# Prompt slots used per expert and block lowered from 28 to 14, with the overflow thresholds moved to match

A Trainium2 kernel in raw Bass, reviewed for correctness before it was run.

## The reference

~~~python
import math
import jax, jax.numpy as jnp
from jax import lax
import numpy as np
D_MODEL = 1024
BATCH = 1
SEQ = 256
DEPTH = 2
DEC_BATCH = 8
DEC_SEQ = 1
PAST_LEN = 2048
PAGE_SIZE = 128
N_AB_LAYERS = (DEPTH + 1) // 2
N_C_LAYERS = DEPTH // 2
CHUNK = 64
GLA_HEADS = 4
GLA_DK = D_MODEL // 2 // GLA_HEADS
GLA_DV = D_MODEL // GLA_HEADS
GLA_KEY = GLA_HEADS * GLA_DK
GLA_VAL = GLA_HEADS * GLA_DV
GLA_RANK = 16
GLA_NORMALIZER = 16.0
SSD_INNER = D_MODEL
SSD_HEADDIM = 64
SSD_HEADS = SSD_INNER // SSD_HEADDIM
SSD_STATE = 128
SSD_GROUPS = 2
SSD_CONV = 4
SSD_CONV_DIM = SSD_INNER + 2 * SSD_GROUPS * SSD_STATE
HG_EXPAND = 128
HG_HEADS = D_MODEL // HG_EXPAND
HG_F = HG_HEADS * HG_EXPAND
HG_I = D_MODEL
HG_DI = HG_I // HG_HEADS
N_EXPERTS = 16
N_GROUPS = 4
EXPERTS_PER_GROUP = N_EXPERTS // N_GROUPS
TOP_K = 2
D_FF_EXPERT = 512
ALPHA = (2 * DEPTH) ** 0.25
BETA = (8 * DEPTH) ** -0.25
EPS = 1e-5
AB_SPLITS = (GLA_KEY, GLA_KEY, GLA_VAL, GLA_VAL, GLA_RANK, SSD_INNER, SSD_CONV_DIM, SSD_HEADS)
AB_IN = sum(AB_SPLITS)
C_SPLITS = (HG_F, HG_F, HG_I, HG_I)
C_IN = sum(C_SPLITS)
kernel_name = 'hybrid_gla_ssd_hgrn2_moe_step'
F32 = jnp.float32
def split_cols(a, sizes):
    offs = np.cumsum(sizes)[:-1].tolist()
    return jnp.split(a, offs, axis=-1)
def heads(a, h):
    return a.reshape(a.shape[:-1] + (h, -1))
def layer_norm(x, w, b):
    xf = x.astype(F32)
    mu = xf.mean(-1, keepdims=True)
    var = jnp.square(xf - mu).mean(-1, keepdims=True)
    return ((xf - mu) * lax.rsqrt(var + EPS) * w + b).astype(x.dtype)
def rms_norm(x, w):
    xf = x.astype(F32)
    return (xf * lax.rsqrt(jnp.mean(xf * xf, -1, keepdims=True) + EPS) * w).astype(x.dtype)
def chunked_gated_linear(q, k, v, g, s0, scalar_decay, out_dtype):
    bsz, L = q.shape[0], q.shape[1]
    C = min(CHUNK, L)
    n = -(-L // C)
    pad = n * C - L
    def prep(a):
        a = jnp.pad(a.astype(F32), [(0, 0), (0, pad)] + [(0, 0)] * (a.ndim - 2))
        a = a.reshape((bsz, n, C) + a.shape[2:])
        return jnp.moveaxis(a, 1, 0)
    qc, kc, vc, gc = prep(q), prep(k), prep(v), prep(g)
    causal = jnp.tril(jnp.ones((C, C), bool))
    def step(S, inp):
        qb, kb, vb, gb = inp
        G = jnp.cumsum(gb, axis=1)
        G_last = G[:, -1]
        if scalar_decay:
            diff = G[:, :, None, :] - G[:, None, :, :]
            decay = jnp.exp(jnp.where(causal[None, :, :, None], diff, -jnp.inf))
            scores = jnp.einsum('bthk,bshk->btsh', qb, kb) * decay
            q_dec = qb * jnp.exp(G)[..., None]
            k_dec = kb * jnp.exp(G_last[:, None] - G)[..., None]
            s_dec = jnp.exp(G_last)[..., None, None]
        else:
            diff = G[:, :, None] - G[:, None, :]
            decay = jnp.exp(jnp.where(causal[None, :, :, None, None], diff, -jnp.inf))
            scores = jnp.einsum('bthk,bshk,btshk->btsh', qb, kb, decay)
            q_dec = qb * jnp.exp(G)
            k_dec = kb * jnp.exp(G_last[:, None] - G)
            s_dec = jnp.exp(G_last)[..., None]
        o = jnp.einsum('btsh,bshv->bthv', scores, vb) + jnp.einsum('bthk,bhkv->bthv', q_dec, S)
        S = S * s_dec + jnp.einsum('bshk,bshv->bhkv', k_dec, vb)
        return S, o
    S, o = lax.scan(step, s0.astype(F32), (qc, kc, vc, gc))
    o = jnp.moveaxis(o, 0, 1).reshape((bsz, n * C) + o.shape[3:])[:, :L]
    return o.astype(out_dtype), S.astype(s0.dtype)
def causal_conv(xbc, buf, w, b):
    L = xbc.shape[1]
    xp = jnp.concatenate([buf.astype(xbc.dtype), xbc], axis=1)
    out = b
    for j in range(SSD_CONV):
        out = out + xp[:, j:j + L] * w[j]
    return jax.nn.silu(out), xp[:, L:]
def ab_mixer(x, s_gla, s_ssd, s_conv, w_in, w_gk2, b_gk2, gla_norm_w, conv_w, conv_b,
             dt_bias, a_log, d_skip, ssd_norm_w, w_out):
    bsz, L, _ = x.shape
    q, k, v, g_out, lr, z, xbc, dt = split_cols(x @ w_in, AB_SPLITS)
    gk = jax.nn.log_sigmoid((lr @ w_gk2 + b_gk2).astype(F32)) / GLA_NORMALIZER
    o_gla, s_gla = chunked_gated_linear(heads(q, GLA_HEADS) * GLA_DK ** -0.5, heads(k, GLA_HEADS),
                                        heads(v, GLA_HEADS), heads(gk, GLA_HEADS), s_gla, False, x.dtype)
    o_gla = (rms_norm(o_gla, gla_norm_w) * jax.nn.silu(heads(g_out, GLA_HEADS))).reshape(bsz, L, GLA_VAL)
    xbc, s_conv = causal_conv(xbc, s_conv, conv_w, conv_b)
    xs, Bm, Cm = split_cols(xbc, (SSD_INNER, SSD_GROUPS * SSD_STATE, SSD_GROUPS * SSD_STATE))
    xs = heads(xs, SSD_HEADS)
    rep = SSD_HEADS // SSD_GROUPS
    Bm = jnp.repeat(heads(Bm, SSD_GROUPS), rep, axis=2)
    Cm = jnp.repeat(heads(Cm, SSD_GROUPS), rep, axis=2)
    dt = jax.nn.softplus(dt.astype(F32) + dt_bias.astype(F32))
    A = -jnp.exp(a_log.astype(F32))
    y, s_ssd = chunked_gated_linear(Cm, Bm * dt[..., None], xs, dt * A, s_ssd, True, x.dtype)
    y = y + d_skip[:, None].astype(y.dtype) * xs
    yz = y.reshape(bsz, L, SSD_INNER) * jax.nn.silu(z)
    yz = rms_norm(heads(yz, SSD_GROUPS), ssd_norm_w.reshape(SSD_GROUPS, -1)).reshape(bsz, L, SSD_INNER)
    out = jnp.concatenate([o_gla, yz], axis=-1) @ w_out
    return out, s_gla, s_ssd, s_conv
def hgrn_mixer(x, s_hg, w_in, lb, norm_w, w_out):
    bsz, L, _ = x.shape
    q, f, i, g = split_cols(x @ w_in, C_SPLITS)
    q = jax.nn.silu(q)
    lb = lb.astype(F32)
    forget = lb + (1.0 - lb) * jax.nn.sigmoid(f.astype(F32))
    o, s_hg = chunked_gated_linear(heads(q, HG_HEADS), heads(1.0 - forget, HG_HEADS), heads(i, HG_HEADS),
                                   heads(jnp.log(forget), HG_HEADS), s_hg, False, x.dtype)
    o = (rms_norm(o, norm_w) * jax.nn.silu(heads(g, HG_HEADS))).reshape(bsz, L, HG_I)
    return o @ w_out, s_hg
def moe(h, router_w, router_bias, w_gate, w_up, w_down):
    bsz, L, D = h.shape
    t = h.reshape(-1, D)
    scores = jax.nn.sigmoid((t @ router_w).astype(F32))
    sel = scores + router_bias.astype(F32)
    grp = lax.top_k(sel.reshape(-1, N_GROUPS, EXPERTS_PER_GROUP), TOP_K)[0].sum(-1)
    best = jnp.argmax(grp, axis=-1)
    in_group = (jnp.arange(N_EXPERTS) // EXPERTS_PER_GROUP)[None, :] == best[:, None]
    _, idx = lax.top_k(jnp.where(in_group, sel, -jnp.inf), TOP_K)
    w = jnp.take_along_axis(scores, idx, axis=-1)
    w = w / w.sum(-1, keepdims=True)
    gates = (jax.nn.one_hot(idx, N_EXPERTS, dtype=F32) * w[..., None]).sum(1)
    y = jnp.zeros(t.shape, F32)
    for e in range(N_EXPERTS):
        he = jax.nn.silu(t @ w_gate[e]) * (t @ w_up[e])
        y = y + gates[:, e:e + 1] * (he @ w_down[e])
    return y.astype(h.dtype).reshape(bsz, L, D)
def trunk(x, st_gla, st_ssd, st_conv, st_hg, p, lbs):
    new_gla, new_ssd, new_conv, new_hg = [], [], [], []
    for layer in range(DEPTH):
        j = layer // 2
        if layer % 2 == 0:
            mix, sg, ss, sc = ab_mixer(x, st_gla[j], st_ssd[j], st_conv[j], p['w_in_ab'][j], p['w_gk2'][j],
                                       p['b_gk2'][j], p['gla_norm_w'][j], p['conv_w'][j], p['conv_b'][j],
                                       p['dt_bias'][j], p['a_log'][j], p['d_skip'][j], p['ssd_norm_w'][j],
                                       p['w_out_ab'][j])
            new_gla.append(sg)
            new_ssd.append(ss)
            new_conv.append(sc)
        else:
            mix, sh = hgrn_mixer(x, st_hg[j], p['w_in_c'][j], lbs[layer], p['hg_norm_w'][j], p['w_out_c'][j])
            new_hg.append(sh)
        x = layer_norm(ALPHA * x + mix, p['ln1_w'][layer], p['ln1_b'][layer])
        ff = moe(x, p['router_w'], p['router_bias'], p['w_gate'][layer], p['w_up'][layer], p['w_down'][layer])
        x = layer_norm(ALPHA * x + ff, p['ln2_w'][layer], p['ln2_b'][layer])
    return x, jnp.stack(new_gla), jnp.stack(new_ssd), jnp.stack(new_conv), jnp.stack(new_hg)
def setup_inputs(seed: int = 0) -> dict:
    key = jax.random.key(seed)
    ks = iter(jax.random.split(key, 40))
    def nrm(shape, scale):
        return jax.random.normal(next(ks), shape, F32) * scale
    ab_off = np.cumsum((0,) + AB_SPLITS)
    ab_scale = np.ones(AB_IN, np.float32)
    ab_scale[ab_off[2]:ab_off[3]] = BETA
    ab_scale[ab_off[6]:ab_off[6] + SSD_INNER] = BETA
    c_off = np.cumsum((0,) + C_SPLITS)
    c_scale = np.ones(C_IN, np.float32)
    c_scale[c_off[2]:c_off[3]] = BETA
    dt0 = jnp.exp(jax.random.uniform(next(ks), (N_AB_LAYERS, SSD_HEADS), F32, math.log(1e-3), math.log(1e-1)))
    dt_bias = dt0 + jnp.log(-jnp.expm1(-dt0))
    a_log = jnp.log(jax.random.uniform(next(ks), (N_AB_LAYERS, SSD_HEADS), F32, 1.0, 16.0))
    return {
        'x_prompt': nrm((BATCH, SEQ, D_MODEL), 1.0),
        'x_sample': nrm((DEC_BATCH, DEC_SEQ, D_MODEL), 1.0),
        'state_gla': nrm((N_AB_LAYERS, DEC_BATCH, GLA_HEADS, GLA_DK, GLA_DV), 1.0),
        'state_ssd': nrm((N_AB_LAYERS, DEC_BATCH, SSD_HEADS, SSD_STATE, SSD_HEADDIM), 0.5),
        'state_conv': nrm((N_AB_LAYERS, DEC_BATCH, SSD_CONV - 1, SSD_CONV_DIM), 1.0),
        'state_hgrn': nrm((N_C_LAYERS, DEC_BATCH, HG_HEADS, HG_EXPAND, HG_DI), 1.0),
        'w_in_ab': nrm((N_AB_LAYERS, D_MODEL, AB_IN), D_MODEL ** -0.5) * jnp.asarray(ab_scale),
        'w_gk2': nrm((N_AB_LAYERS, GLA_RANK, GLA_KEY), GLA_RANK ** -0.5),
        'b_gk2': nrm((N_AB_LAYERS, GLA_KEY), 0.1),
        'gla_norm_w': 1.0 + nrm((N_AB_LAYERS, GLA_DV), 0.02),
        'conv_w': nrm((N_AB_LAYERS, SSD_CONV, SSD_CONV_DIM), SSD_CONV ** -0.5),
        'conv_b': nrm((N_AB_LAYERS, SSD_CONV_DIM), 0.02),
        'dt_bias': dt_bias,
        'a_log': a_log,
        'd_skip': 1.0 + nrm((N_AB_LAYERS, SSD_HEADS), 0.02),
        'ssd_norm_w': 1.0 + nrm((N_AB_LAYERS, SSD_INNER), 0.02),
        'w_out_ab': nrm((N_AB_LAYERS, GLA_VAL + SSD_INNER, D_MODEL), (GLA_VAL + SSD_INNER) ** -0.5 * BETA),
        'w_in_c': nrm((N_C_LAYERS, D_MODEL, C_IN), D_MODEL ** -0.5) * jnp.asarray(c_scale),
        'lower_bounds': nrm((DEPTH, HG_F), 0.1),
        'hg_norm_w': 1.0 + nrm((N_C_LAYERS, HG_DI), 0.02),
        'w_out_c': nrm((N_C_LAYERS, HG_I, D_MODEL), HG_I ** -0.5 * BETA),
        'router_w': nrm((D_MODEL, N_EXPERTS), D_MODEL ** -0.5),
        'router_bias': nrm((N_EXPERTS,), 0.01),
        'w_gate': nrm((DEPTH, N_EXPERTS, D_MODEL, D_FF_EXPERT), D_MODEL ** -0.5),
        'w_up': nrm((DEPTH, N_EXPERTS, D_MODEL, D_FF_EXPERT), D_MODEL ** -0.5),
        'w_down': nrm((DEPTH, N_EXPERTS, D_FF_EXPERT, D_MODEL), D_FF_EXPERT ** -0.5 * BETA),
        'ln1_w': 1.0 + nrm((DEPTH, D_MODEL), 0.02),
        'ln1_b': nrm((DEPTH, D_MODEL), 0.02),
        'ln2_w': 1.0 + nrm((DEPTH, D_MODEL), 0.02),
        'ln2_b': nrm((DEPTH, D_MODEL), 0.02),
    }
def reference(x_prompt, x_sample, state_gla, state_ssd, state_conv, state_hgrn,
              w_in_ab, w_gk2, b_gk2, gla_norm_w, conv_w, conv_b, dt_bias, a_log, d_skip, ssd_norm_w, w_out_ab,
              w_in_c, lower_bounds, hg_norm_w, w_out_c,
              router_w, router_bias, w_gate, w_up, w_down,
              ln1_w, ln1_b, ln2_w, ln2_b):
    p = dict(w_in_ab=w_in_ab, w_gk2=w_gk2, b_gk2=b_gk2, gla_norm_w=gla_norm_w, conv_w=conv_w, conv_b=conv_b,
             dt_bias=dt_bias, a_log=a_log, d_skip=d_skip, ssd_norm_w=ssd_norm_w, w_out_ab=w_out_ab,
             w_in_c=w_in_c, hg_norm_w=hg_norm_w, w_out_c=w_out_c, router_w=router_w, router_bias=router_bias,
             w_gate=w_gate, w_up=w_up, w_down=w_down, ln1_w=ln1_w, ln1_b=ln1_b, ln2_w=ln2_w, ln2_b=ln2_b)
    lbs = jax.nn.softmax(lower_bounds.astype(F32), axis=0)
    lbs = jnp.cumsum(lbs, axis=0) - lbs[0]
    bp = x_prompt.shape[0]
    def zeros_like_state(s):
        return jnp.zeros((s.shape[0], bp) + s.shape[2:], x_prompt.dtype)
    y_prompt, gla_p, ssd_p, conv_p, hg_p = trunk(x_prompt, zeros_like_state(state_gla), zeros_like_state(state_ssd),
                                                 zeros_like_state(state_conv), zeros_like_state(state_hgrn), p, lbs)
    y_sample, gla_s, ssd_s, conv_s, hg_s = trunk(x_sample, state_gla, state_ssd, state_conv, state_hgrn, p, lbs)
    return (y_prompt, y_sample, gla_p, ssd_p, conv_p, hg_p, gla_s, ssd_s, conv_s, hg_s)
_drawn_inputs = setup_inputs
def setup_inputs(seed=0):
    import zlib
    import numpy as np
    out = dict(_drawn_inputs(seed))
    spreads = {}
    factors = {'gla_norm_w': 3.294, 'ssd_norm_w': 3.456, 'hg_norm_w': 3.36}
    for name, (base, spread) in spreads.items():
        noise = np.random.default_rng([zlib.crc32(name.encode()), seed]).standard_normal(out[name].shape)
        drawn = base * np.exp(spread * noise) if base else spread * noise
        out[name] = __import__('jax').numpy.asarray(drawn.astype(out[name].dtype))
    for name, factor in factors.items():
        out[name] = (out[name] * factor).astype(out[name].dtype)
    return out
~~~

## The kernel before

This version passed the check below.

Parts that the change does not touch are left out, as marked.

~~~python
import itertools
from contextlib import ExitStack
import concourse.bass as bass
from concourse import mybir
F32 = mybir.dt.float32
ALU = mybir.AluOpType
ACT = mybir.ActivationFunctionType
AX = mybir.AxisListType.X
P = 128
D = 1024
DC = D // P
NP = 256
NB = 8
T = NP + NB
DEPTH = 2
ALPHA = (2 * DEPTH) ** 0.25
EPS = 1e-5
C = 64
NC = NP // C
CS = 128
NCS = NP // CS
E_N, E_G, E_K, FF = 16, 4, 2, 512
SLOTS = 6
SLOT_W = 4096
HEAD_SCALE = 128 ** -0.5
SSD_HEADS = 16
QUADS = E_N // E_G
SLOT_MARKS = QUADS + 1
ROWS = P // E_G
DCAP = NB // 2
PCAP = ROWS - DCAP
SPREAD_N = P + NB
SCATTER = ((0, 3), (3, 6), (6, 8))
NORM_GLA, NORM_SSD, NORM_HG = 256, 512, 128
BIG = 1.0e30
V_BGK, V_GLAN, V_SSDN, V_LN1W, V_LN1B, V_LN2W, V_LN2B, V_HGN, V_LB = 0, 4, 6, 14, 30, 46, 62, 78, 79
V_N = 95
FORGET0, VAL0, OGATE0 = 8, 16, 24
C_AHEAD = [FORGET0 + h for h in range(8)] + [0, VAL0, 1, VAL0 + 1]
C_PLACE = [3 * h for h in range(8)] + [3 * h + 1 for h in range(8)] + [24 + h for h in range(8)] + [32 + h for h in range(8)]
C_LATER = [c for h in (0, 2, 4) for c in (h + 2, VAL0 + h + 2, OGATE0 + h // 2, h + 3, VAL0 + h + 3)]
C_ORDER = C_AHEAD + C_LATER + [OGATE0 + h for h in range(3, 8)]
C_FEED = (2, 4, 1, 0, 2, 1, 2, 2, 0, 0, 4, 2)
C_POINTS = [12] + [(DC * 12 + sum(C_FEED) * h + at) // DC
                   for h in range(8) for at in (sum(C_FEED[:4]), sum(C_FEED[:7]), sum(C_FEED))]
ROUTER_W = 32
VEC_N = V_N + DC * E_N + E_N + 8
Q0, K0, VV0, G0, Z0, XS0, B0, C0 = 0, 4, 8, 16, 24, 32, 40, 42
AB_CHUNKS = 44
AB_ORDER = [Q0, K0, VV0, VV0 + 1, Q0 + 1, K0 + 1, VV0 + 2, VV0 + 3,
# ... lines 51 to 56 left out
AB_AHEAD, AB_GLA, AB_SSD = 6, 8, 32
HEAD_FEED = (4, 4, 4, 5, 4, 4, 4, 8, 0, 0, 8, 3)
HEAD_POINTS = (sum(HEAD_FEED[:4]), sum(HEAD_FEED[:7]), sum(HEAD_FEED))
AB_POINTS = [AB_GLA] + [(DC * AB_GLA + HEAD_POINTS[2] * h + at) // DC for h in range(4) for at in HEAD_POINTS]
GLA_FILLS = [AB_ORDER[AB_POINTS[k]:AB_POINTS[k + 1]] for k in range(12)]
CONV = [c for fills in GLA_FILLS for c in fills if c >= XS0]
CONV_AT = {(1, "first"): [0], (1, "scores"): [1], (1, "late"): [2], (2, "first"): [3], (2, "scores"): [4], (2, "late"): [5],
           (2, "end"): [6], (3, "first"): [7], (3, "scores"): [8], (3, "late"): [9]}
TANH_AT = {(1, 1): [0], (1, 2): [1, 2], (2, 1): [3], (2, 2): [4, 5], (3, 0): [6], (3, 1): [7], (3, 2): [8, 9]}
SILU_AT = {(2, "first"): [0, 1], (2, "scores"): [2], (2, "end"): [3], (3, "first"): [4, 5], (3, "late"): [6, 7]}
GATED = [c for c in AB_ORDER if G0 <= c < XS0]
# ... lines 68 to 71 left out
def trunk_program(nc, ins, outs):
# ... lines 73 to 75 left out
    v_rows = [nc.dram_tensor(f"v_rows{i}", (nh, NB, dv), F32, kind="Internal").ap() for i, (nh, dv) in enumerate(((4, 256), (8, 128)))]
    g_rows = nc.dram_tensor("g_rows", (2, NCS, 8, CS), F32, kind="Internal").ap()
    eg_rows = nc.dram_tensor("eg_rows", (SSD_HEADS, CS), F32, kind="Internal").ap()
    step_rows = nc.dram_tensor("step_rows", (1, SSD_HEADS, NB), F32, kind="Internal").ap()
    xd_rows = nc.dram_tensor("xd_rows", (2, NB, 512), F32, kind="Internal").ap()
    with ExitStack() as ctx:
        def sb(name, shape, dt=F32):
            return ctx.enter_context(nc.sbuf_tensor(name, shape, dt))
        sems = {}
        def sem(name):
            if name not in sems:
                sems[name] = ctx.enter_context(nc.semaphore(name))
            return sems[name]
        bank = [ctx.enter_context(nc.psum_tensor(f"bank{i}", [P, 512], F32)) for i in range(8)]
# ... lines 90 to 92 left out
        A = A_all[:, 0:AB_CHUNKS * T].rearrange("p (a t) -> p a t", t=T)
        W = sb("W", [P, 10816])
# ... lines 95 to 112 left out
        causal, strict = tri[:, 1:P + 1], tri[:, 0:P]
        iota = sb("iota", [P, ROWS])
        over = sb("over", [P, 1], mybir.dt.int32)
        eps_col = sb("eps_col", [P, 1])
        spread = sb("spread", [P, SLOT_W])
        XB = spread[:, 0:3072].rearrange("p (b n) -> p b n", n=512)
# ... lines 119 to 134 left out
        HALF = NB // 2
# ... lines 136 to 157 left out
        PLACE = [0, 1, 0, 1, 0, 1, 0, 1, 0, 1, 0, 2, 3, 4, 5, 2, 3, 1, 0]
        PLACE += [4, 5, 2, 3, 1, 0, 4, 5, 2, 3, 4, 5]
        NTH = [PLACE[:n + 1].count(PLACE[n]) for n in range(len(PLACE))]
        HALF_W = SLOT_W // 2
        BEFORE = [max([m for m in range(n) if PLACE[m] == PLACE[n]], default=-1) for n in range(len(PLACE))]
        MOE_PAIRS = 3 * E_N
        QUAD_PAIRS = MOE_PAIRS // QUADS
        A_HOMES, SPREAD_HOME, XY_HOME = (6, 7, 8), 9, 10
        REST_HOMES = [[SPREAD_HOME, 7, 4, 5, 2, 3, 1, 0, 6, 8],
                      [6, 2, 3, SPREAD_HOME, 8, 1, 0, 4, 5, 7]]
        FIRST_ORDER = [[7, 0, 1, 2, 3, 4, 5, 6, 8, 9, 10],
                       [0, 1, 2, 7, 3, 4, 5, 6, 8, 9, 10]]
        CYCLE, FIRST = len(REST_HOMES[0]), len(FIRST_ORDER[0])
        FIRST_HOMES = [r[:7] + [XY_HOME] + r[7:] for r in REST_HOMES]
        HOMES = [[f[k] if k < FIRST else r[(k - FIRST) % CYCLE] for k in range(MOE_PAIRS)]
                 for f, r in zip(FIRST_HOMES, REST_HOMES)]
        GROUPS = MOE_PAIRS // 2 + 1
        FILLS = 6
        HALVED = range(FIRST, FIRST + 2)
        FILL_PARTS = [sum(2 if k in HALVED else 1 for k in range(2 * n, 2 * n + 2)) for n in range(GROUPS - 1)] + [2]
        READ_MARKS = MOE_PAIRS // 2 + 2
# ... lines 179 to 226 left out
        NORM_ADDS = {"act": (0, 2, 4, 6), "dve": (3, 5, 7), "pool": (1,)}
# ... lines 228 to 231 left out
        SQUARES = DC + 2 * len(SCATTER)
        BLOCK_PARTS = (slice(0, P), slice(P, T))
# ... lines 234 to 249 left out
        BACK_BANKS = ((0, 1, 2, 3, 6, 7), (2, 3, 6, 4, 2, 3))
# ... lines 251 to 254 left out
        def gathered(eng, affine, i, n):
            eng.wait_ge(sem("gather_ready"), 4 * n + (i + 1))
            for c in (2 * i, 2 * i + 1):
                at = 8 * (n // QUADS) + c
                done = affine(xg[:, c, :, 0:PCAP],
                              gather_bank(i)[:, c % 2 * 8 * PCAP:(c % 2 + 1) * 8 * PCAP].rearrange("p (r s) -> p r s", r=8),
                              cols[:, V_LN1W + at:V_LN1W + at + 1], cols[:, V_LN1B + at:V_LN1B + at + 1])
            done.then_inc(sem(f"xg_copied{i % 2}"), 1)
# ... lines 263 to 267 left out
        def _(sp):
# ... lines 269 to 336 left out
            def fill_over(layer):
                sp.wait_ge(sem("over_known"), layer + 1)
                flag = sp.value_load(over[0:1, 0:1], min_val=0, max_val=1)
                with sp.If(flag > 0):
                    sp.wait_ge(sem("moe_read"), READ_MARKS * (layer + 1))
# ... lines 342 to 397 left out
        SEL = area(10368, 2, E_G, ROWS)
        WS = gkg[:, :, :].rearrange("p a t -> p (a t)")[:, 0:2 * QUADS * P]
        WS_SLOTS = WS.rearrange("p (q b g s) -> p q b g s", q=QUADS, b=2, g=E_G)
        WS2 = W[0:NB, 8256:8256 + 2 * QUADS * P]
        WS2_SLOTS = WS2.rearrange("p (q b g s) -> p q b g s", q=QUADS, b=2, g=E_G)
        xtm = area(0, 2, D)
        xg = area(2048, DC, 2 * E_G, ROWS)
        xacc = area(4096, DC, T)
        Y = area(6208, 2, D)
        PT = area(8256, 2 * QUADS, SPREAD_N)
# ... lines 408 to 433 left out
        SC = area(6144, 2, NP)
        SC_BLOCKS = area(6144, 2 * NC // 2, P)
        ST = W[:, 6656:8704].rearrange("p (i c v) -> p i c v", i=2, c=NC)
        HSQ = area(8704, 512)
        hms = sb("hms", [P, 2, 4])
        READ = area(9248, 256)
# ... lines 440 to 464 left out
        def rows_bank(n):
            return bank[6 if n else 5]
        def v_loads(layer, h):
            return h + 1 if layer == 0 else (4 if h % 2 == 0 else 0) + h // 2 + 1
        def update_out(layer, dv, c):
            return bank[((0, 2) if layer else (0, 1))[c % 2]][:, c // 2 * dv:(c // 2 + 1) * dv]
        def score_bank(layer):
            return bank[4 if layer else 2]
        def read_turned(n, J):
            return bank[{3: 2, 11: 4}.get(n, 6)][:, 256:256 + J * P]
        def x_spread(b):
            return XB[:, b, :] if b < 6 else XB_LATE[:, b - 6, :]
        def slot_ready(eng, n):
            eng.wait_ge(sem(f"slot_filled{PLACE[n]}"), 16 * NTH[n])
        s_E = W[:, 0:2048].rearrange("p (c h t) -> p c h t", c=NCS, h=8)
        s_xdt = area(2048, NCS, 512)
        s_xw = area(3072, NCS, 512)
        s_btm = area(4096, NCS, P)
        s_g0 = area(4352, NCS, P)
        s_S = area(4608, NCS, 512)
        s_eg = area(5632, 512)
        s_yi = area(6144, 512)
        s_xdec = area(6656, 512)
        XB_LATE = area(7168, 2, 512)
        s_read = area(8320, 512)
        s_cz = W[:, 8832:9088]
        s_cz_columns = W[:, 8832:9090].rearrange("p (i x) -> p i x", x=129)[:, :, 0:P:32]
        s_sq = area(9344, 4, T)
        s_tm = area(10400, 4, 16)
        s_w = area(10464, 2, 16)
        s_el = area(10496, 2, 16)
        s_dd = area(10528, 16)
        s_steps = W[:, 10544:10672]
        s_egd = s_steps.rearrange("p (h b) -> p b h", h=SSD_HEADS)
        dtT_rows = A_all[:, AB_CHUNKS * T:(AB_CHUNKS + 3) * T].rearrange("p (a t) -> p a t", t=T)
        dtT = dtT_rows[0:16]
        @block.gpsimd
        def _(pool):
            st = Steps(pool, "pool_steps")
            st.add(pool.memset(ident[:, :], 0.0))
            st.add(pool.memset(ones[:, :], 1.0))
            st.add(pool.memset(mean_ones[:, :], 1.0 / D))
            st.add(pool.memset(tri[:, :], 1.0))
            st.add(pool.memset(eps_col[:, :], EPS))
            st.add(pool.memset(score[:, :, :], 0.5))
            st.add(pool.memset(restart[:, :], 1.0))
            st.add(pool.memset(later[:, :], 1.0))
            for i in range(2):
                st.add(pool.iota(rt[:, 0, i, 0:4].bitcast(mybir.dt.int32), pattern=[[-1, 4]], base=2 + i, channel_multiplier=0))
            st.add(pool.iota(over_iota.bitcast(mybir.dt.int32), pattern=[[1, 64]], base=1, channel_multiplier=0))
            st.settle()
            st.add(pool.tensor_copy(iota[:, 0:PCAP], over_iota[:, 0:PCAP].bitcast(mybir.dt.int32)))
            st.add(pool.memset(iota[:, PCAP:ROWS], -1.0))
            st.add(pool.affine_select(out=ident[:, :], in_=ident[:, :], compare_op=ALU.not_equal, fill=1.0, base=0,
                                      pattern=[[-1, P]], channel_multiplier=1))
            st.add(pool.affine_select(out=tri[:, :], in_=tri[:, :], compare_op=ALU.is_ge, fill=0.0, base=-1,
                                      pattern=[[1, P + 1]], channel_multiplier=-1))
            st.add(pool.memset(restart[:, :].rearrange("p (c t) -> p c t", t=C)[:, :, 0:1], 0.0))
            for i in range(2):
                st.add(pool.tensor_copy(wins[:, 4 * i:4 * i + 4], rt[:, 0, i, 0:4].bitcast(mybir.dt.int32)))
            four = lambda t: t[:, :].rearrange("p (a b) -> p a b", a=4)
            st.add(pool.affine_select(out=four(later), in_=four(later), compare_op=ALU.is_ge, fill=0.0, base=-1,
                                      pattern=[[-1, 4], [1, 4]], channel_multiplier=0))
            st.settle()
            st.add(pool.memset(SC_BLOCKS, 0.0))
            st.add(pool.memset(W[:, 5632:6144], 0.0))
            st.add(pool.memset(dtT_rows[:, :, :], 0.0))
            st.settle()
            pool.sem_inc(sem("consts_made"), 1)
            def store_prompt_state(layer, h, dv, dst_p):
                pool.wait_ge(sem("heads_states_ready"), 4 * layer + h + 1)
                pool.dma_start(dst_p[0, 0, h], ST[:, h % 2, NC - 1, 0:dv]).then_inc(
                    sem(f"heads_prompt_state_stored{h % 2}"), 16)
            def prompt_states_stored(heads):
                for i in range(2):
                    pool.wait_ge(sem(f"heads_prompt_state_stored{i}"), 16 * heads // 2)
            def spread_v(layer, h, dv):
                n = 4 * layer + h
                pool.wait_ge(sem("heads_rows_stored"), 16 * (n + 1))
                if layer == 0 and h >= 1:
                    pool.wait_ge(sem("heads_dec_updated"), 2 * n)
                if layer == 1 and h >= 2:
                    pool.wait_ge(sem("heads_dec_updated"), 2 * (n - 1))
                at = 1024 * v_home(layer, h)
                pool.dma_start(spread[:, at:at + NB * dv],
                               v_rows[layer][h:h + 1].rearrange("o b v -> o (b v)").to_broadcast([P, NB * dv])).then_inc(
                    sem(f"heads_dec_spread{v_home(layer, h)}"), 16)
            def gate_head_gla(h):
                pool.wait_ge(sem("in0_tanh"), GATED.index(G0 + 2 * h + 1) + 1)
                chunk_copied(pool, G0 + 2 * h + 1)
                for j in range(2):
                    t = gate_tanh(G0 + 2 * h + j)
                    st.add(pool.tensor_scalar(t, t, 1.0, glan_half[:, j:j + 1], ALU.add, ALU.mult))
                st.settle()
                for j in range(2):
                    g = A[:, G0 + 2 * h + j, :]
                    st.add(pool.tensor_tensor(g, g, gate_tanh(G0 + 2 * h + j), ALU.mult))
                st.settle()
                pool.wait_ge(sem("heads_out_placed"), h + 1)
                pool.wait_ge(sem("heads_reads_placed"), h + 1)
                for j in range(2):
                    o = A[:, VV0 + 2 * h + j, :]
                    st.add(pool.tensor_tensor(o, o, A[:, G0 + 2 * h + j, :], ALU.mult))
                st.settle()
                pool.sem_inc(sem("heads_gated"), 1)
            def gate_head_hg(h):
                c_copied(pool, OGATE0 + h)
                g = A[:, C_PLACE[OGATE0 + h], :]
                st.run(pool.tensor_scalar(g, g, cols[:, V_HGN:V_HGN + 1], None, ALU.mult))
                pool.wait_ge(sem("heads_out_placed"), 4 + h + 1)
                pool.wait_ge(sem("heads_reads_placed"), 4 + h + 1)
# ... lines 576 to 601 left out
            pool.wait_ge(sem("vectors_loaded"), 32)
            st.run(pool.tensor_scalar(glan_half[:, :], cols[:, V_GLAN:V_GLAN + 2], 0.5, None, ALU.mult))
            pool.dma_start(conv_old, state_conv[0, :, 1:3]).then_inc(sem("conv_stored"), 16)
            pool.wait_ge(sem("dt_steps"), 1)
# ... lines 606 to 669 left out
            def expert_start(layer):
                pool.wait_ge(sem("decode_inputs"), 2 * layer + 1)
                for g in range(E_G):
                    st.add(pool.tensor_copy(xg[:, :, g:2 * E_G:E_G, PCAP:ROWS],
                                            normed_decode.rearrange("p c (b i) -> p c b i", b=2)))
                st.settle()
                pool.sem_inc(sem("decode_inputs"), 1)
            def norm_adds(k, bcol):
                for i, c in enumerate(NORM_ADDS["pool"]):
                    pool.wait_ge(sem("norm_scaled"), DC * k + c + 1)
                    pool.tensor_scalar(xT[:, c, :], xT[:, c, :], cols[:, bcol + c:bcol + c + 1], None, ALU.add
                                       ).then_inc(sem("norm_done_pool"), 1)
                pool.wait_ge(sem("norm_done_pool"), k + 1)
# ... lines 683 to 713 left out
        def _(pe):
# ... lines 715 to 757 left out
            pe.wait_ge(sem("gkz_ready"), 1)
            def gated_heads(layer, nh, dv, qa, ka, va, v_ready, between, fill, tail=lambda: None):
                H0, J = 4 * layer, dv // P
                def turn_v(h):
# ... lines 762 to 889 left out
            for g in range(2):
                BT, CT = A[:, B0 + g, :], A[:, C0 + g, :]
# ... lines 892 to 1004 left out
            def experts(layer):
# ... lines 1006 to 1045 left out
                def gather(q):
                    for i in range(4):
# ... lines 1048 to 1053 left out
                        for c in range(2):
                            for b in range(2):
                                at = (2 * c + b) * E_G * PCAP
                                mm = pe.matmul(gather_bank(i)[:, at:at + E_G * PCAP],
                                               xtm[:, b, (2 * i + c) * P:(2 * i + c + 1) * P],
                                               SEL[:, b, :, 0:PCAP], start=True, stop=True)
                        mm.then_inc(sem("gather_ready"), 1)
                def gate_up(q, i):
                    for half in range(2):
# ... lines 1063 to 1065 left out
                        for part in range(parts):
                            c0 = 4 * half + 4 // parts * part
                            for b in range(2):
# ... lines 1069 to 1073 left out
                                for c in range(c0, c0 + 4 // parts):
                                    if i == 0 and b == 0 and c % 2 == 0:
                                        pe.wait_ge(sem(f"xg_copied{c // 2 % 2}"), 2 * (L0 + q) + c // 4 + 1)
                                    for g in range(E_G):
                                        mm = pe.matmul(out[ROWS * g:ROWS * (g + 1), :], xg[:, c, E_G * b + g, :], w[g][:, c % 4 // 2, c % 2, :],
                                                       start=(c == 0), stop=(c == DC - 1))
                                if b == 0 and half == 1:
# ... lines 1081 to 1087 left out
                def down(q, i):
                    expert_ready(pe, layer, q, 2, i)
                    w = [expert_half(layer, q, 2, i, g) for g in range(E_G)]
                    for b in range(2):
# ... lines 1092 to 1095 left out
                        for f in range(4):
                            for g in range(E_G):
                                mm = pe.matmul(down_bank(i, b)[ROWS * g:ROWS * (g + 1), :].rearrange("p (j n) -> p j n", j=2),
                                               hT[:, b, f * P + ROWS * g:f * P + ROWS * (g + 1)], w[g][:, f],
                                               start=(f == 0), stop=(f == 3))
                        mm.then_inc(sem("moe_read" if b else "block_done"), 1)
                def down_last():
                    q = QUADS - 1
                    w = [expert_half(layer, q, 2, 1, g) for g in range(E_G)]
                    for j in range(2):
                        expert_ready(pe, layer, q, 2, 1, j)
                        for b in range(2):
                            for f in range(4):
                                for g in range(E_G):
                                    mm = pe.matmul(last_bank(j, b)[ROWS * g:ROWS * (g + 1), 0:256],
                                                   hT[:, b, f * P + ROWS * g:f * P + ROWS * (g + 1)], w[g][:, f, j, :],
                                                   start=(f == 0), stop=(f == 3))
                            mm.then_inc(sem("moe_read" if b else "block_done"), 1)
# ... lines 1114 to 1148 left out
                for q in range(QUADS):
                    gate_up(q, 0)
                    if q == 0:
                        turn_weights()
                        flag = pe.value_load(over[0:1, 0:1], min_val=0, max_val=1)
                    if q + 1 == QUADS:
                        pe.wait_ge(sem("norm_ahead"), 4 * layer + 2)
# ... lines 1156 to 1273 left out
        def _(act):
# ... lines 1275 to 1506 left out
            def experts(layer):
# ... lines 1508 to 1562 left out
                act.wait_ge(sem("over_known"), layer + 1)
                flag = act.value_load(over[0:1, 0:1], min_val=0, max_val=1)
                for q in range(QUADS):
                    silu(q, 0)
# ... lines 1567 to 1622 left out
            experts(1)
            norm_part(3, V_LN2B + 8, None)
            stage_end(act, 7)
        @block.vector
        def _(dve):
# ... lines 1628 to 1635 left out
            dve.wait_ge(sem("small_loaded"), 16)
            dve.tensor_scalar(dtT[:, 0, :], bank[5][0:16, 0:T], small[:, 0:1], None, ALU.add).then_inc(sem("small_copied"), 1)
            dve.wait_ge(sem("vectors_loaded"), 32)
            dve.tensor_tensor(lbc[:, 2, :], cols[:, V_LB + 8:V_LB + 16], cols[:, V_LB:V_LB + 8], ALU.subtract
                              ).then_inc(sem("lb_steps"), 1)
            st.add(dve.tensor_scalar(convc[:, :, 24:29], convc[:, :, 24:29], 0.5, None, ALU.mult))
            for h in range(4):
                dve.wait_ge(sem("gk_ready"), h + 1)
                st.add(dve.tensor_scalar(gkz[:, h, :], bank[h][:, 0:T], cols[:, V_BGK + h:V_BGK + h + 1], None, ALU.add))
            st.settle()
            dve.wait_ge(sem("small_copied"), 2)
            dve.sem_inc(sem("gkz_ready"), 1)
            dve.wait_ge(sem("gates_ln"), 1)
            st.run(dve.tensor_scalar(small[:, 2:3], small[:, 2:3], -1.0, None, ALU.mult))
            dve.wait_ge(sem("gates_ln"), 2)
            st.run(dve.tensor_scalar(gkz[:, :, :], gkz[:, :, :], 0.0, 1.0 / 16.0, ALU.min, ALU.mult))
            st.run(dve.scalar_tensor_tensor(gkg[:, :, :], gka[:, :, :], -1.0 / 16.0, gkz[:, :, :], ALU.mult, ALU.add))
            dve.wait_ge(sem("gates_ln"), 3)
            st.run(dve.scalar_tensor_tensor(dtT[:, 0, :], dtT[:, 0, :], 0.0, dtT[:, 1, :], ALU.max, ALU.add))
            st.run(dve.tensor_scalar(dtT[:, 2, :], dtT[:, 0, :], small[:, 2:3], None, ALU.mult))
            for c in range(NCS):
                s = slice(c * CS, (c + 1) * CS)
# ... lines 1658 to 1694 left out
            def gated_heads(layer, nh, dv, qa, ka, ga, oa, scale, q_ready, fill):
# ... lines 1696 to 1717 left out
                def queries(h):
                    st.run(dve.tensor_scalar(query_columns(h), qa(h)[:, NP:T].rearrange("p (i q) -> p i q", i=2), scale, None, ALU.mult))
                    dve.sem_inc(sem("heads_queries"), 1)
                def mask(h):
# ... lines 1722 to 1763 left out
                def scaled(h):
                    dve.wait_ge(sem("heads_roots"), H0 + h + 1)
                    st.add(dve.tensor_scalar(READ[:, 0:dv], bank[3][:, 0:dv], hms[:, h % 2, 2:3], None, ALU.mult))
                    for i in range(2):
                        st.add(dve.tensor_scalar(tokens(layer, dv)[:, i, :], bank[5][:, i * dv:(i + 1) * dv],
                                                 hms[:, h % 2, i:i + 1], None, ALU.mult))
                    st.settle()
                    dve.sem_inc(sem("heads_scaled"), 1)
# ... lines 1772 to 1821 left out
            for g in range(2):
# ... lines 1823 to 1845 left out
                def sums_read(of):
                    dve.wait_ge(sem("ssd_square_sums"), of + 1)
                    st.run(dve.tensor_scalar(gkg[:, of, :], bank[3][:, 0:T], EPS, None, ALU.add))
                    dve.sem_inc(sem("ssd_normed"), 1)
                def distances(pr):
# ... lines 1851 to 1967 left out
            def norm_scale(k, wcol, bcol):
# ... lines 1969 to 1973 left out
                def shift(c):
                    dve.wait_ge(sem("norm_scaled"), DC * k + c + 1)
                    dve.tensor_scalar(xT[:, c, :], xT[:, c, :], cols[:, bcol + c:bcol + c + 1], None, ALU.add
                                      ).then_inc(sem("norm_done_dve"), 1)
                scale(0)
# ... lines 1979 to 1989 left out
            def affine(out, x, w, b):
                return dve.tensor_scalar(out, x, w, b, ALU.mult, ALU.add)
            place = rt[:, 4, 0:2, :]
            def over_rows(a, q):
                return a[:, 0:2, q:E_N:E_G].rearrange("p b (g o) -> p b g o", o=1).to_broadcast([P, 2, E_G, ROWS])
            def one_hot(out, q):
                return dve.tensor_tensor(
                    out, iota[:, :].rearrange("p (b g s) -> p b g s", b=1, g=1).to_broadcast([P, 2, E_G, ROWS]),
                    over_rows(rt[:, 4, :, :], q), ALU.is_equal)
            def route(layer):
                st.add(dve.memset(pairs[:, 1, :].rearrange("p (n x) -> p n x", x=16)[:, :, 0:16:5], 0.0))
                dve.wait_ge(sem("moe_scores"), layer + 1)
                sel, t1, oh = rt[:, 0, :, :], rt[:, 2, :, :], rt[:, 3, :, :]
                mx = rt[:, 5, :, 8:9]
                grp = rt[:, 5, :, 0:4]
                tt(sel, score[:, :, :], rbias[:, :].rearrange("p (o e) -> p o e", o=1).to_broadcast([P, 3, E_N]), ALU.add)
                def each(t, n):
                    return t.rearrange("p n (e o) -> p n e o", o=1).to_broadcast([P, n, 4, 4])
                def other(t, n):
                    return t.rearrange("p n (o j) -> p n o j", o=1).to_broadcast([P, n, 4, 4])
                def turned(t):
                    return t.rearrange("p n e j -> p n j e")
                def table(t, n):
                    return t[:, :].rearrange("p (n e j) -> p n e j", n=1, e=4).to_broadcast([P, n, 4, 4])
                def wins_of(k, n):
                    return wins[:, 4 * k:4 * k + 4].rearrange("p (n e) -> p n e", n=1).to_broadcast([P, n, 4])
                v = rt[:, 0, :, :].rearrange("p b (g i) -> p (b g) i", i=4)
                sums = pairs[:, 0, 0:72].rearrange("p (n x) -> p n x", x=6)
                beats = pairs[:, 1, :].rearrange("p (n e j) -> p n e j", e=4, j=4)
                beats_at = pairs[:, 1, :].rearrange("p (n x) -> p n x", x=16)
                gbeats, gdiff = (rt[:, i, :, :].rearrange("p b (e j) -> p b e j", j=4) for i in (4, 3))
                gw = rt[:, 5, :, 4:8]
                gsel = pairs[:, 0, 96:108]
                chosen_by, chosen = (rt[:, i, :, :].rearrange("p b (g i) -> p (b g) i", i=4) for i in (1, 3))
                at = 0
                for gap in (1, 2, 3):
                    n = 4 - gap
                    st.add(dve.tensor_tensor(sums[:, :, at:at + n], v[:, :, 0:n], v[:, :, gap:4], ALU.add))
                    at += n
                for gap in (1, 2, 3):
                    n = 4 - gap
                    above, below = slice(gap, gap + 5 * (n - 1) + 1, 5), slice(4 * gap, 16, 5)
                    st.add(dve.tensor_tensor(beats_at[:, :, above], v[:, :, 0:n], v[:, :, gap:4], ALU.is_ge))
                    st.add(dve.tensor_tensor(beats_at[:, :, below], v[:, :, gap:4], v[:, :, 0:n], ALU.is_gt))
                dve.wait_ge(st.sem, st.n - 6)
                st.run(dve.tensor_reduce(grp, pairs[:, 0, 0:72].rearrange(
                    "p (b g x) -> p b g x", b=3, g=4), AX, ALU.max))
                st.add(dve.tensor_tensor(gbeats, each(grp, 3), other(grp, 3), ALU.is_ge))
                st.add(dve.tensor_reduce(chosen_by, beats, AX, ALU.add))
                dve.wait_ge(st.sem, st.n - 1)
                st.run(dve.tensor_tensor(gbeats, gbeats, table(later, 3), ALU.mult))
                st.run(dve.tensor_tensor(gdiff, gbeats, turned(gbeats), ALU.subtract))
                st.run(dve.tensor_reduce(gw, gdiff, AX, ALU.add))
                st.run(dve.tensor_tensor(gsel.rearrange("p (b g) -> p b g", b=3), gw, wins_of(1, 3), ALU.is_ge))
                dve.scalar_tensor_tensor(chosen, chosen_by, 1.5, gsel.rearrange("p (n o) -> p n o", o=1).to_broadcast([P, 12, 4]),
                                         ALU.is_ge, ALU.mult).then_inc(sem("moe_chosen"), 1)
                dve.wait_ge(sem("moe_chosen"), layer + 1)
                tt(gate[:, :, :], score[:, :, :], oh, ALU.mult)
                psum = bank[3][:, 0:2 * E_N].rearrange("p (b e) -> p b e", e=E_N)
                dve.wait_ge(sem("moe_places"), 2 * layer + 1)
                st.run(dve.scalar_tensor_tensor(place, psum, 1.0, oh[:, 0:2, :], ALU.add, ALU.mult))
                one_hot(SEL[:, :, :, :], 0).then_inc(sem("moe_slots"), 1)
                st.run(dve.tensor_reduce(mx, gate[:, :, :], AX, ALU.add))
                st.run(dve.reciprocal(mx, mx))
                tt(gate[:, :, :], gate[:, :, :], mx.to_broadcast([P, 3, E_N]), ALU.mult)
                for q in range(1, QUADS):
                    st.add(one_hot(WS_SLOTS[:, q], q))
                dve.wait_ge(sem("moe_places"), 2 * layer + 2)
                st.run(dve.tensor_reduce(mx[:, 0, :], bank[1][:, 0:2 * E_N], AX, ALU.max))
                st.run(dve.tensor_scalar(over[:, :], mx[:, 0, :], PCAP + 0.5, None, ALU.is_gt))
                dve.wait_ge(sem("moe_slots"), SLOT_MARKS * layer + 1)
                dve.sem_inc(sem("moe_slots"), 1)
                dve.sem_inc(sem("over_known"), 1)
                for i in (1, 3):
                    gathered(dve, affine, i, QUADS * layer)
                norm_scale(2 * layer, V_LN1W + 8 * layer, V_LN1B + 8 * layer)
                def over_gates():
                    st.run(dve.tensor_scalar(t1[:, 0:2, :], place, PCAP + 0.5, None, ALU.is_gt))
                    tt(rt[:, 6, 0:2, :], t1[:, 0:2, :], gate[:, 0:2, :], ALU.mult)
                def weigh_decode(b):
                    st.add(dve.tensor_tensor(
                        WS2_SLOTS[:, :, b, :, PCAP:ROWS],
                        ident[0:NB, DCAP * b:DCAP * (b + 1)].rearrange("p (q g i) -> p q g i", q=1, g=1).to_broadcast(
                            [NB, QUADS, E_G, DCAP]),
                        gate[0:NB, 2, :].rearrange("p (g q o) -> p q g o", q=QUADS, o=1).to_broadcast([NB, QUADS, E_G, DCAP]),
                        ALU.mult))
                st.add(dve.memset(WS2, 0.0))
                for q in range(QUADS):
                    st.add(dve.tensor_tensor(WS_SLOTS[:, q], WS_SLOTS[:, q] if q else SEL[:, :, :, :],
                                             over_rows(gate[:, :, :], q), ALU.mult))
                st.settle()
                one_hot(SEL[:, :, :, :], 1).then_inc(sem("moe_slots"), 1)
                for b in range(2):
                    weigh_decode(b)
                st.settle()
                dve.sem_inc(sem("moe_weighted"), 1)
                over_gates()
                st.settle()
            def experts(layer):
                E0 = E_N * layer
                if layer == 0:
                    dve.sem_inc(sem("over_hidden"), 2)
                    dve.sem_inc(sem("over_added"), 2)
                L0 = QUADS * layer
                def hidden(q):
                    for b in range(2):
                        dve.wait_ge(sem("moe_silu"), 2 * (L0 + q) + b + 1)
                        if b:
                            dve.wait_ge(sem("moe_read"), halves_read(layer, q, 1, 1))
                        else:
                            dve.wait_ge(sem("block_done"), block_mark(layer, q, 1))
                        dve.tensor_tensor(hid[:, b, :], hid[:, b, :], up_bank(b)[:, :], ALU.mult).then_inc(sem("moe_hidden"), 1)
                def copies(q):
                    for i in range(2):
                        dve.wait_ge(sem("moe_read"), halves_read(layer, q, 2, i))
                        dve.tensor_copy(Y[:, 1, 512 * i:512 * (i + 1)], down_bank(i, 1)[:, :]).then_inc(sem("y_copied1"), 1)
                def sum_ahead():
                    dve.wait_ge(sem("moe_added"), 12 * (L0 + QUADS - 1))
                    st.run(dve.tensor_tensor(late_sums[:, :, :], xacc[:, 0:4, :], xacc[:, 4:8, :], ALU.add))
                    st.run(dve.tensor_tensor(late_sums[:, 0:2, :], late_sums[:, 0:2, :], late_sums[:, 2:4, :], ALU.add))
                    st.run(dve.tensor_tensor(late_sums[:, 0, :], late_sums[:, 0, :], late_sums[:, 1, :], ALU.add))
                    dve.sem_inc(sem("norm_ahead"), 1)
                    dve.wait_ge(sem("norm_sum"), 4 * layer + 3)
                    st.run(minus_mean())
                def minus_mean():
                    mean = mean_bank(2 * layer + 1)[:, 0:T]
                    return dve.tensor_tensor(xacc[:, :, :], xacc[:, :, :], mean.rearrange(
                        "p (o t) -> p o t", o=1).to_broadcast([P, DC, T]), ALU.subtract)
                def centred_copies():
                    q = QUADS - 1
# ... lines 2120 to 2133 left out
                    dve.wait_ge(sem("norm_ahead"), 4 * layer + 4)
                    dve.tensor_scalar(Y[:, 1, 0:512], down_bank(0, 1)[:, :], row_means[:, 1, 3:4], None, ALU.add).then_inc(
                        sem("y_copied1"), 1)
                def out_read(b, n):
# ... lines 2138 to 2142 left out
                def add_back(q):
                    if q == 0:
                        dve.wait_ge(sem("moe_residual"), layer + 1)
                    for b in range(2):
                        for j, (c0, c1) in enumerate(SCATTER):
# ... lines 2148 to 2152 left out
                            for part, of in ((slice(P * b, P * (b + 1)), slice(0, P)), (slice(NP, T), slice(P, SPREAD_N))):
                                dve.tensor_tensor(xacc[:, c0:c1, part], xacc[:, c0:c1, part], back[:, :, of], ALU.add).then_inc(
                                    sem("moe_added"), 1)
                flag = dve.value_load(over[0:1, 0:1], min_val=0, max_val=1)
                for q in range(QUADS):
                    hidden(q)
# ... lines 2159 to 2209 left out
            for h in range(8):
                dve.wait_ge(sem("in1_copied"), h + 1)
                k, f = A[:, 3 * h + 2, :], A[:, 3 * h + 1, :]
                st.run(dve.tensor_scalar(k, f, -1.0, 1.0, ALU.mult, ALU.add))
                st.run(dve.tensor_scalar(k, k, lbc[:, 1, h:h + 1], None, ALU.mult))
                st.run(dve.tensor_scalar(f, k, -1.0, 1.0, ALU.mult, ALU.add))
            dve.sem_inc(sem("hg_steps"), 1)
            dve.wait_ge(sem("hg_steps"), 2)
            gated_heads(1, 8, 128, lambda h: A[:, 3 * h, :], lambda h: A[:, 3 * h + 2, :], lambda h: A[:, 3 * h + 1, :],
                        lambda h: A[:, C_PLACE[VAL0 + h]:C_PLACE[VAL0 + h] + 1, :], 1.0, lambda h: c_copied(dve, h), lambda h, i: None)
            stage_end(dve, 5)
            fold_router(1)
# ... lines 2222 to 2231 left out
_OUTS = {"y": (128, 8, 264), "gla_p": (1, 1, 4, 128, 256), "ssd_p": (2, 128, 512), "conv_rows": (128, 12, 11),
         "hg_p": (1, 1, 8, 128, 128), "gla_s": (2, 128, 4096), "ssd_s": (2, 128, 4096), "conv_old": (8, 2, 1536),
         "hg_s": (2, 128, 4096)}
def kernel(**inputs):
# ... lines 2236 to 2279 left out
    for name, a in laid.items():
        a = np.ascontiguousarray(a)
        arrays[f"in_{name}"] = a
        ins.append(nc.dram_tensor(f"in_{name}", a.shape, mybir.dt.from_np(a.dtype), kind="ExternalInput").ap())
    for name, shape in _OUTS.items():
        outs.append(nc.dram_tensor(f"out_{name}", shape, F32, kind="ExternalOutput").ap())
# ... lines 2286 to 2290 left out
    ssd_p = o["ssd_p"].reshape(2, P, 8, 64).transpose(0, 2, 1, 3).reshape(1, 1, SSD_HEADS, P, 64)
    conv_s = np.concatenate([o["conv_old"], conv[3:, None, :]], axis=1)[None]
    return (y[None, :NP], y[NP:, None], o["gla_p"], ssd_p, conv[None, None, :3], o["hg_p"],
            states_of(o["gla_s"], NB, 4, 256), states_of(o["ssd_s"], NB, SSD_HEADS, 64), conv_s,
            states_of(o["hg_s"], NB, 8, 128))
~~~

## The change

Each expert has 32 rows per block of 128 prompt tokens, 28 for prompt tokens (PCAP) and 4 for decode tokens. The change lets the fast path use only the first 14 prompt rows: the slot table `iota` holds -1 from column 14 on, so no later place matches a slot. The overflow flag and the overflow gates move to 14.5, so tokens placed 15th or later go through the overflow branch. At an average of 16 tokens per expert and block, that branch runs in both layers while shapes and banks stay as they were.

~~~diff
--- before.py
+++ after.py
@@ -513,9 +513,9 @@
                 st.add(pool.iota(rt[:, 0, i, 0:4].bitcast(mybir.dt.int32), pattern=[[-1, 4]], base=2 + i, channel_multiplier=0))
             st.add(pool.iota(over_iota.bitcast(mybir.dt.int32), pattern=[[1, 64]], base=1, channel_multiplier=0))
             st.settle()
             st.add(pool.tensor_copy(iota[:, 0:PCAP], over_iota[:, 0:PCAP].bitcast(mybir.dt.int32)))
-            st.add(pool.memset(iota[:, PCAP:ROWS], -1.0))
+            st.add(pool.memset(iota[:, 14:ROWS], -1.0))
             st.add(pool.affine_select(out=ident[:, :], in_=ident[:, :], compare_op=ALU.not_equal, fill=1.0, base=0,
                                       pattern=[[-1, P]], channel_multiplier=1))
             st.add(pool.affine_select(out=tri[:, :], in_=tri[:, :], compare_op=ALU.is_ge, fill=0.0, base=-1,
                                       pattern=[[1, P + 1]], channel_multiplier=-1))
@@ -2055,17 +2055,17 @@
                 for q in range(1, QUADS):
                     st.add(one_hot(WS_SLOTS[:, q], q))
                 dve.wait_ge(sem("moe_places"), 2 * layer + 2)
                 st.run(dve.tensor_reduce(mx[:, 0, :], bank[1][:, 0:2 * E_N], AX, ALU.max))
-                st.run(dve.tensor_scalar(over[:, :], mx[:, 0, :], PCAP + 0.5, None, ALU.is_gt))
+                st.run(dve.tensor_scalar(over[:, :], mx[:, 0, :], 14.5, None, ALU.is_gt))
                 dve.wait_ge(sem("moe_slots"), SLOT_MARKS * layer + 1)
                 dve.sem_inc(sem("moe_slots"), 1)
                 dve.sem_inc(sem("over_known"), 1)
                 for i in (1, 3):
                     gathered(dve, affine, i, QUADS * layer)
                 norm_scale(2 * layer, V_LN1W + 8 * layer, V_LN1B + 8 * layer)
                 def over_gates():
-                    st.run(dve.tensor_scalar(t1[:, 0:2, :], place, PCAP + 0.5, None, ALU.is_gt))
+                    st.run(dve.tensor_scalar(t1[:, 0:2, :], place, 14.5, None, ALU.is_gt))
                     tt(rt[:, 6, 0:2, :], t1[:, 0:2, :], gate[:, 0:2, :], ALU.mult)
                 def weigh_decode(b):
                     st.add(dve.tensor_tensor(
                         WS2_SLOTS[:, :, b, :, PCAP:ROWS],
~~~

## The check

The check is the build for the chip, then a run in the instruction-level simulator with its race detector on. The run must end, and the outputs must be finite and agree with the reference within bounds. The ways it can end:

A. it passes
B. a data race: two accesses to the same memory (SBUF, PSUM or DRAM) that nothing orders, a PSUM bank conflict among them
C. a semaphore race: a wait that different increments can meet, or an increment or clear that is not ordered with a wait and can change what the wait sees
D. deadlock or hang: instructions wait on each other for ever, whether the build finds the cycle, the simulator stops, or the run times out
E. NaN or inf turns up in an output or on the way
F. wrong values: finite, but they differ from the reference by more than the check allows
G. a read of memory that was never written or still holds another tile's data, or an access out of bounds
H. the build refuses the kernel: no space, an operand or instruction that the hardware rules do not allow, or a check of the builder such as low-precision accumulation
I. the chip stops the program with an error

## The review, before the run

**Constants.** ROWS = 128 // 4 = 32, DCAP = 4 and PCAP = 28. The copy from `over_iota` puts 1..28 in `iota[:, 0:28]`. The old memset put -1 in columns 28..31, so the two writes were disjoint. The new memset covers columns 14..31.

**Slot table, the riskiest place.** Two Pool instructions now write columns 14..27 on all 128 partitions:
- `st.add(pool.tensor_copy(iota[:, 0:PCAP], ...))`
- `st.add(pool.memset(iota[:, 14:ROWS], -1.0))`

The end value is right only if the memset lands second. Between the two there is no `st.settle()`, no `st.run` and no other wait. The next settle comes after the affine_selects, the `restart` memset and the `wins` copies. It orders both writes before later readers but not against each other.

Program order on Pool is weak cover. The Trainium skill's "GPSIMD Engine Reference" says that completion gates whoever waits on the instruction's semaphore and does not hold back the next Pool instruction. Each core keeps its own partitions, so the silicon may well give -1. A detector that works from semaphore order still sees two unordered writes to the same bytes.

The rest of the kernel suggests that it treats same-engine overlaps this way:
- `restart` is set to 1.0, settled, and only then partly overwritten with 0.0.
- In `route`, `dve.memset(WS2, 0.0)` and the reads of SEL are followed by `st.settle()` before SEL and WS2 are written again. No read-after-write needs that settle.
- The shown code outside PE has no other overlapping pair on one engine without a wait.

**Selection and gates.** `place` is `(psum + 1) * oh`: 0 for a token not chosen, else 1 and up. `one_hot` compares it with `iota`, so places 1..14 get a slot and 15 and up get none. SEL and WS_SLOTS use the same table and agree. `over_gates` uses `place > 14.5`, the exact complement, and `over` uses the same limit on the largest count. No token is dropped or counted twice. Safe.

**Empty slots.** Rows 14..27 gather zeros and become the LN bias after `affine`. They are finite, and their WS weight is zero. Rows with no token already occurred before. Safe.

**Decode rows.** `xg[..., PCAP:ROWS]` and `WS2_SLOTS[..., PCAP:ROWS]` keep 28..31, and `iota` is still -1 there. Safe.

**Overflow branch.** The average count is 128 * 2 / 16 = 16, so a maximum above 14.5 is all but certain in both layers, and `flag` is 1 each time. At a limit of 28 the branch was probably skipped on most inputs. Its fills, conditional increments, and the `over_hidden` and `over_added` counts therefore get real use here. Most of that code is not shown, so a stale count or a slot reused too early cannot be excluded. It would come after the start-up writes.

**Flag ordering.** `over` is written with `st.run`, then `over_known` is raised. SP and ACT wait for `layer + 1`. PE loads it after `turn_weights`. This is unchanged.

**Shapes, space, numerics.** No tensor grows, `iota[:, 14:32]` is in bounds and 4-byte aligned, and no new instruction kind appears. The sum order changes for overflow tokens, in fp32. Safe.

**Least trust:** the overlapping copy and memset on `iota[:, 14:28]`, then the seldom-run overflow branch.

Chances: A 25%, B 59%, C 2%, D 4%, E 1%, F 5%, G 2%, H 1%, I 1%.

Forecast: B

## The result

The version failed with a data race.

~~~text
RaceCondition: Single-core race (core 0)
WRITE(iota) without proper synchronization with prior op WRITE(iota) which is Pool instruction #17, but this WRITE is only synchronized with Pool instructions through #16.
Prior Instruction I-608 :  PL TensorCopy wait:S[pool_steps]>=11 out=[dt.float32@iota_set:[[32, 128], [1, 28]]] in=[dt.int32@W_set+5200:[[10816, 128], [1, 28]]]  update:S[pool_steps]++1
Current Instruction I-609 :  PL Memset out=[dt.float32@iota_set+14:[[32, 128], [1, 18]]] mode=Const constant=3212836864  update:S[pool_steps]++1
~~~

## The repair

A later version passed the same check. Against the failing version:

~~~diff
--- before.py
+++ after.py
@@ -507,19 +507,19 @@
             st.add(pool.memset(tri[:, :], 1.0))
             st.add(pool.memset(eps_col[:, :], EPS))
             st.add(pool.memset(score[:, :, :], 0.5))
             st.add(pool.memset(restart[:, :], 1.0))
             st.add(pool.memset(later[:, :], 1.0))
             for i in range(2):
                 st.add(pool.iota(rt[:, 0, i, 0:4].bitcast(mybir.dt.int32), pattern=[[-1, 4]], base=2 + i, channel_multiplier=0))
             st.add(pool.iota(over_iota.bitcast(mybir.dt.int32), pattern=[[1, 64]], base=1, channel_multiplier=0))
             st.settle()
-            st.add(pool.tensor_copy(iota[:, 0:PCAP], over_iota[:, 0:PCAP].bitcast(mybir.dt.int32)))
+            st.add(pool.tensor_copy(iota[:, 0:14], over_iota[:, 0:14].bitcast(mybir.dt.int32)))
             st.add(pool.memset(iota[:, 14:ROWS], -1.0))
             st.add(pool.affine_select(out=ident[:, :], in_=ident[:, :], compare_op=ALU.not_equal, fill=1.0, base=0,
                                       pattern=[[-1, P]], channel_multiplier=1))
             st.add(pool.affine_select(out=tri[:, :], in_=tri[:, :], compare_op=ALU.is_ge, fill=0.0, base=-1,
                                       pattern=[[1, P + 1]], channel_multiplier=-1))
             st.add(pool.memset(restart[:, :].rearrange("p (c t) -> p c t", t=C)[:, :, 0:1], 0.0))
             for i in range(2):
                 st.add(pool.tensor_copy(wins[:, 4 * i:4 * i + 4], rt[:, 0, i, 0:4].bitcast(mybir.dt.int32)))
             four = lambda t: t[:, :].rearrange("p (a b) -> p a b", a=4)
~~~

## Why

The fault lies in two adjacent Pool writes to `iota`. The copy still ended at PCAP, and the memset now started at 14:

- `st.add(pool.tensor_copy(iota[:, 0:PCAP], over_iota[:, 0:PCAP].bitcast(mybir.dt.int32)))`
- `st.add(pool.memset(iota[:, 14:ROWS], -1.0))`

With ROWS = 32 and PCAP = 28, the copy writes columns 0 to 27 and the memset writes columns 14 to 31. They share columns 14 to 27 on all 128 partitions. Before the change both slices used the same bound, PCAP, so they met at column 28 without overlapping and needed no order.

The tool message matches this. The prior instruction has `out=[dt.float32@iota_set:[[32, 128], [1, 28]]]`. The current one has `out=[dt.float32@iota_set+14:[[32, 128], [1, 18]]]` with constant 3212836864, which is the bit pattern of -1.0.

The copy carries `wait:S[pool_steps]>=11`. That is the `st.settle()` above it, which covers eight memsets, two `rt` iotas and the `over_iota` iota, eleven steps in all. The copy itself is the twelfth step. The memset carries no wait, so nothing known to it covers that step. This is what "only synchronized with Pool instructions through #16" says, with the copy as #17. The next `st.settle()` comes after both writes. It orders them before later readers but does not order one against the other.

The intended result depends on the memset landing second. If the copy landed second, columns 14 to 27 would hold 15 to 28. Tokens at those places would then match a slot through `one_hot`, and `place > 14.5` would also hand their gates to the overflow path. They would be counted twice.

The repair changes one line: the copy becomes `iota[:, 0:14]` from `over_iota[:, 0:14]`. The two writes now cover columns 0 to 13 and 14 to 31, so no byte is written twice and no order is needed. This cures the fault and does not merely silence the check, because the final contents no longer depend on timing. The values are the intended ones: 1 to 14, then -1.

The memset line and both 14.5 thresholds stay as they were in the failing version, and that version with the repaired copy passed. The thresholds therefore had no part in the failure. An `st.settle()` between the two writes should also order them, at the price of a wait (not run).

The failing run stopped at this race, so by itself it says nothing about the overflow branch. The passing repair does, for the inputs of the check. The mean count is 128 * 2 / 16 = 16, so some expert in a block must have at least 16 tokens. If `bank[1]` holds those counts, as its use suggests (the lines that fill it are left out), the flag was 1 in both layers. Other inputs are not settled.

## On a chip

Harm on a chip is not shown and looks unlikely. The Trainium skill's "GPSIMD Engine Reference" gives each Pool core its own 16 partitions and says that a core starts the next instruction after finishing its share of the last, and here the same core writes the same partitions both times. That page warns of reads across cores and does not say outright that two successive writes by one core land in order, so the -1 values would rest on behaviour that the code does not enforce.

## The review in hindsight

The review named the failing pair and the right letter. The deciding step was to turn the slice bounds into numbers, "The new memset covers columns 14..31" against a copy into `iota[:, 0:28]`, and then to look for a wait between the two and find none. Reading the kernel's own habit, such as settling `restart` before overwriting part of it, supported the forecast that same-engine overlaps are judged by semaphore order.

One flaw is small. It called a maximum above 14.5 "all but certain". With 256 assignments over 16 experts the mean is 16, so the maximum is at least 16 without exception, if `bank[1]` holds the counts as the review took it to. Its second suspicion, the overflow branch, did not come true: the repaired version kept the 14.5 limits and passed.

## What to carry to other kernels

When a named bound is replaced by a literal in one slice, find every other slice that uses that bound and write out the column ranges. Two writes that used to meet at a shared edge can come to overlap. Program order on Pool did not satisfy the race detector here: the second write to the same bytes needs a wait on the first or an explicit drain between them, or the ranges must be made disjoint. A settle after both writes orders them for readers, not against each other.
